# A change to a kernel

A Trainium2 kernel in Tile. Each change is traced through the code before it is run; then its result is given, and at the end why.

## The inputs

From the reference program:

~~~python
D_MODEL = 1024
BATCH = 1
SEQ = 512
DEPTH = 1
N_MEM = 256
N_BRANCH = 3
BRANCH_W = D_MODEL // 2
LRU_BLOCKS = 4
LRU_BLOCK = BRANCH_W // LRU_BLOCKS
CONV_W = 4
LRU_C = 8.0
GLA_HEADS = 4
GLA_DV = BRANCH_W // GLA_HEADS
GLA_DK = GLA_DV // 2
GLA_KW = GLA_HEADS * GLA_DK
GLA_RANK = 16
GLA_TAU = 16.0
GLA_CHUNK = 64
S5_GROUP = 16
S5_GROUPS = BRANCH_W // S5_GROUP
S5_STATE = 64
XA_HEADS = 4
XA_HD = D_MODEL // XA_HEADS
D_FF = -(-8 * D_MODEL // (3 * 256)) * 256
DN_ALPHA = (2 * DEPTH) ** 0.25
DN_BETA = (8 * DEPTH) ** -0.25
LN_EPS = 1e-5
IN_SIZES = (BRANCH_W, BRANCH_W,
            GLA_KW, GLA_KW, BRANCH_W,
            BRANCH_W, GLA_RANK,
            BRANCH_W,
            N_BRANCH * D_MODEL)
D_IN = sum(IN_SIZES)
IN_SPLITS = tuple(int(s) for s in np.cumsum(IN_SIZES)[:-1])
kernel_name = 'hybrid_rglru_gla_s5_deepnorm'
_first_inputs = setup_inputs
_narrow_inputs = setup_inputs
~~~

The reference program's inputs, by name, type and shape:

~~~text
x: float32 [1, 512, 1024]
mem: float32 [1, 256, 1024]
ln_in_g: float32 [1024]
ln_in_b: float32 [1024]
w_in: float32 [1, 1024, 6160]
b_in: float32 [1, 6160]
lru_conv_w: float32 [1, 4, 512]
lru_conv_b: float32 [1, 512]
lru_w_a: float32 [1, 4, 128, 128]
lru_b_a: float32 [1, 512]
lru_w_i: float32 [1, 4, 128, 128]
lru_b_i: float32 [1, 512]
lru_lambda: float32 [1, 512]
gla_w_lr: float32 [1, 16, 256]
gla_b_lr: float32 [1, 256]
gla_norm_g: float32 [1, 128]
s5_lam_re: float32 [1, 32, 64]
s5_lam_im: float32 [1, 32, 64]
s5_log_dt: float32 [1, 32]
s5_b_re: float32 [1, 32, 64, 16]
s5_b_im: float32 [1, 32, 64, 16]
s5_c_re: float32 [1, 32, 16, 64]
s5_c_im: float32 [1, 32, 16, 64]
s5_d: float32 [1, 512]
s5_w_glu: float32 [1, 512, 512]
s5_b_glu: float32 [1, 512]
w_branch: float32 [1, 3, 512, 1024]
w_mix_out: float32 [1, 1024, 1024]
ln1_g: float32 [1, 1024]
ln1_b: float32 [1, 1024]
xa_w_q: float32 [1, 1024, 1024]
xa_w_kv: float32 [1, 1024, 2048]
xa_w_o: float32 [1, 1024, 1024]
ln2_g: float32 [1, 1024]
ln2_b: float32 [1, 1024]
ffn_w_gu: float32 [1, 1024, 5632]
ffn_w_down: float32 [1, 2816, 1024]
ln3_g: float32 [1, 1024]
ln3_b: float32 [1, 1024]
~~~

## The kernel

This version passes the check below. Parts that the changes do not touch are left out, as marked.

~~~python
import math
from contextlib import ExitStack
import concourse.bass as bass
import concourse.tile as tile
from concourse import mybir
from concourse._compat import with_exitstack
from concourse.masks import make_identity
F32 = mybir.dt.float32
F32R = mybir.dt.float32r
U8 = mybir.dt.uint8
AF = mybir.ActivationFunctionType
ALU = mybir.AluOpType
AX = mybir.AxisListType
P = 128
D = 1024
SEQ = 512
NMEM = 256
KD = D // P
FF = 2816
KF = FF // P
NT = SEQ // P
ALPHA = 2.0 ** 0.25
EPS = 1e-5
COLS = {}
# ... lines 25 to 28 left out
    COLS[_name] = _n
    _n += _w
NCOL = _n
NBUF_RAW = 5
NBUF_W = 4
AHEAD = 2
DMA_AHEAD = 5
NHEAP = 68
@with_exitstack
def hybrid_kernel(ctx: ExitStack, tc: tile.TileContext, I, out, dbg=None):
    nc = tc.nc
    const = ctx.enter_context(tc.tile_pool(name="const", bufs=1))
    rawp = ctx.enter_context(tc.tile_pool(name="raw", bufs=NBUF_RAW))
    wp = ctx.enter_context(tc.tile_pool(name="wp", bufs=NBUF_W))
    heap = ctx.enter_context(tc.tile_pool(name="heap", bufs=NHEAP))
    big = ctx.enter_context(tc.tile_pool(name="big", bufs=2))
    small = ctx.enter_context(tc.tile_pool(name="small", bufs=8))
    psp = ctx.enter_context(tc.tile_pool(name="ps", bufs=8, space=bass.MemoryType.PSUM))
    drp = ctx.enter_context(tc.tile_pool(name="dr", bufs=1, space=bass.MemoryType.DRAM))
    ctx.enter_context(tc.manual_schedule())
    uid = [0]
    def nm(s):
        uid[0] += 1
        return f"{s}{uid[0]}"
    def H(s, dt=F32):
        return heap.tile([P, 512], dt, tag="h", name=nm(s))
    def S(s, n):
        return small.tile([P, 32], F32, tag="s", name=nm(s))[:, :n]
    def PS(s):
        return psp.tile([P, 512], F32, tag="ps", name=nm(s))
    V, A, G, T = nc.vector, nc.scalar, nc.gpsimd, nc.tensor
    def split(hi, lo, src):
        A.activation(hi, src, AF.Copy)
        V.tensor_tensor(lo, src, hi.bitcast(F32), ALU.subtract)
    def hilo(s, src):
        hi, lo = H(s, F32R), H(s, F32R)
        split(hi, lo, src)
        return hi, lo
    def tap(name, ap, idx=None):
        if dbg is not None and name in dbg:
            d = dbg[name] if idx is None else dbg[name][idx]
            nc.sync.dma_start(d, ap)
    order = []
    def add(name, n, size=1024):
        for i in range(n):
            order.append((name, i, size))
    add("w_xk", 8)
    add("w_u", 4)
    add("w_s", 4)
    add("w_g", 4)
    add("w_qk", 4)
    add("w_lr", 1, 128)
    for n in ("a", "c", "b"):
        for f in range(KD):
            order.append(("w_gate" + n, f, 1024))
            if f % 2 == 0:
                order.append(("w_br" + n, f // 2, 1024))
        if n == "a":
            add("w_v", 4)
            add("w_og", 4)
            add("w_glu", 2)
    add("w_mix", 8)
    add("w_xv", 8)
    add("w_xq", 8)
    add("w_xo", 8)
    add("w_gu", 2 * KF)
    add("w_dn", KF)
    raws, splits = {}, {}
    st = {"dma": 0, "split": 0}
    def dma_to(n):
        while st["dma"] < min(n, len(order)):
            i = st["dma"]
            name, j, size = order[i]
            raws[i] = rawp.tile([P, 1024], F32, tag="raw", name=nm("raw"))
            nc.sync.dma_start(raws[i][:, :size], I[name][j])
            st["dma"] += 1
    def split_to(n):
        while st["split"] < min(n, len(order)):
            i = st["split"]
            dma_to(i + 1)
            size = order[i][2]
            hi = wp.tile([P, 1024], F32R, tag="hi", name=nm("whi"))
            lo = wp.tile([P, 1024], F32R, tag="lo", name=nm("wlo"))
            r = raws.pop(i)
            split(hi[:, :size], lo[:, :size], r[:, :size])
            splits[i] = (hi, lo)
            st["split"] += 1
    nxt = [0]
    def take(name, ahead=AHEAD):
        i = nxt[0]
        assert order[i][0] == name, (order[i], name)
        nxt[0] += 1
        split_to(i + 1 + ahead)
        dma_to(st["split"] + DMA_AHEAD)
        return splits.pop(i)
    bg = []
    def slot(budget=3000.0, only=None):
        b = budget
        for e in list(bg):
            if e[1] > 0:
                e[1] -= 1
        for e in list(bg):
            while e in bg and b > 0 and e[1] == 0:
                try:
                    c = next(e[0])
                    if c < 0:
                        e[1] = int(-c)
                    else:
                        b -= c
                except StopIteration:
                    bg.remove(e)
    def start_bg(gen):
        e = [gen, 0]
        bg.append(e)
        return e
    def finish(e):
        while e in bg:
            try:
                next(e[0])
            except StopIteration:
                bg.remove(e)
    def finish_all(*es):
        while any(e in bg for e in es):
            for e in es:
                if e in bg:
                    try:
                        next(e[0])
                    except StopIteration:
                        bg.remove(e)
    def mm3(ps, w, x, first, last):
        T.matmul(ps, lhsT=w[0], rhs=x[0], start=first, stop=False)
        T.matmul(ps, lhsT=w[0], rhs=x[1], start=False, stop=False)
        T.matmul(ps, lhsT=w[1], rhs=x[0], start=False, stop=last)
    def cut(pair, *idx):
        return pair[0][idx], pair[1][idx]
    ALL = slice(None)
    def wstat(ps, unit, act, nk=KD, k0=0, cols=slice(0, SEQ)):
        for k in range(nk):
            s = slice((k0 + k) * P, (k0 + k + 1) * P)
            mm3(ps[:, cols], cut(unit, ALL, s), cut(act[k], ALL, cols), k == 0, k == nk - 1)
    ident = const.tile([P, P], F32, name="ident")
    pc = const.tile([P, NCOL], F32, name="pc")
    mh = const.tile([P, 16], F32, name="mh")
    smask = const.tile([P, SEQ], F32, name="smask")
    cmask = const.tile([P, P], U8, name="cmask")
    one = const.tile([P, 1], F32, name="one")
    wlr2 = const.tile([16, 256], F32, name="wlr2")
    gbh = const.tile([P, 24], F32, name="gbh")
    lrsp = const.tile([P, 8], F32, name="lrsp")
    def col(name, i=0, n=1):
        c = COLS[name] + i
        return pc[:, c:c + n]
    def ln_params(j):
        g, b = [], []
        for c in range(2):
            for lst, row in ((g, 2 * j), (b, 2 * j + 1)):
                t = H("lnp")
                A.dma_start(t, I["lnp"][row:row + 1, c * 512:(c + 1) * 512].partition_broadcast(P))
                lst.append(t)
        return g, b
    def ln_stats(r):
        bs = S("bs", 12)
        for c in range(2):
            V.bn_stats(bs[:, 6 * c:6 * c + 6], r[c])
        return bs
    def ln_apply(r, bs, gb):
        mv, rs = S("mv", 2), S("rs", 1)
        V.bn_aggr(mv, bs.rearrange("p (a b) -> p a b", b=6))
        V.tensor_scalar(rs, mv[:, 1:2], EPS, None, ALU.add)
        G.tensor_tensor(rs, rs, mh[:, 0:1], ALU.pow)
        h = []
        for c in range(2):
            t, o = H("lt"), H("lh")
            V.scalar_tensor_tensor(t, r[c], mv[:, 0:1], gb[0][c], ALU.subtract, ALU.mult)
            V.scalar_tensor_tensor(o, t, rs, gb[1][c], ALU.mult, ALU.add)
            h.append(o)
        return h
    def ln_T(h, t, hT):
        for c in range(2):
            ps = PS("tp")
            for i in range(4):
                T.transpose(ps[:, i * P:(i + 1) * P], h[c][:, i * P:(i + 1) * P], ident)
            for i in range(4):
                k = 4 * c + i
                src, dst = ps[:, i * P:(i + 1) * P], slice(t * P, (t + 1) * P)
                split(hT[k][0][:, dst], hT[k][1][:, dst], src)
    def new_T(s):
        return [(H(s + "h", F32R), H(s + "l", F32R)) for _ in range(KD)]
    mraw = [H("mraw") for _ in range(4)]
    for c in range(4):
        nc.sync.dma_start(mraw[c], I["memT"][:, c * 512:(c + 1) * 512])
    x = []
    for t in range(NT):
        x.append([H("x"), H("x")])
        for c in range(2):
            A.dma_start(x[t][c], I["x"][t * P:(t + 1) * P, c * 512:(c + 1) * 512])
    A.dma_start(pc, I["pcol"])
    gb = ln_params(0)
    A.dma_start(wlr2, I["wlr2"])
    make_identity(nc, ident)
    V.memset(mh, -0.5)
    V.memset(one, 1.0)
    G.memset(smask, 1.0)
    G.memset(smask.rearrange("p (c j) -> p c j", j=64)[:, :, 0:1], 0.0)
    memT = []
    for c in range(4):
        hl = hilo("memT", mraw[c])
        for k in range(2):
            memT.append(cut(hl, ALL, slice(k * 256, (k + 1) * 256)))
    h0T = new_T("h0T")
    h0 = []
    def ln_in():
        for t in range(NT):
            bs = ln_stats(x[t])
            yield 1200
            h = ln_apply(x[t], bs, gb)
            h0.append(h)
            yield 2400
            ln_T(h, t, h0T)
            yield 1200
    e = start_bg(ln_in())
    kT = []
    for f in range(8):
        w = take("w_xk")
        if f % 2 == 0:
            ps = PS("kT")
        for k in range(KD):
            mm3(ps[:, (f % 2) * 256:(f % 2) * 256 + 256], cut(w, ALL, slice(k * P, (k + 1) * P)), memT[k],
                k == 0, k == KD - 1)
        if f % 2 == 1:
            t = H("kT")
            A.activation(t, ps, AF.Copy)
            kT.append(t)
        slot(3000)
    finish(e)
    h0d = drp.tile([SEQ, D], F32, name="h0d")
    for t in range(NT):
        for c in range(2):
            G.dma_start(h0d[t * P:(t + 1) * P, c * 512:(c + 1) * 512], h0[t][c])
            tap("h0", h0[t][c], (slice(t * P, (t + 1) * P), slice(c * 512, (c + 1) * 512)))
    del x, gb, h0, mraw
    V.tensor_scalar(gbh, col("gate", 0, 24), 0.5, None, ALU.mult)
    def lru_sp():
        lam = col("lam", 0, 4)
        t0, t1, t2, z, z2, acc = (S("sp", 4) for _ in range(6))
        V.tensor_scalar(t0, lam, -1.0, None, ALU.mult)
        V.tensor_tensor(t1, lam, t0, ALU.max)
        A.activation(t1, t1, AF.Exp, scale=-1.0)
        V.tensor_scalar(t2, t1, 2.0, None, ALU.add)
        V.reciprocal(t2, t2)
        V.tensor_tensor(z, t1, t2, ALU.mult)
        V.tensor_tensor(z2, z, z, ALU.mult)
        V.memset(acc, 1.0 / 17.0)
        for n in (15, 13, 11, 9, 7, 5, 3, 1):
            V.tensor_tensor(acc, acc, z2, ALU.mult)
            V.tensor_scalar(acc, acc, 1.0 / n, None, ALU.add)
        V.tensor_tensor(acc, acc, z, ALU.mult)
        V.tensor_scalar(t0, t0, 0.0, None, ALU.max)
        V.scalar_tensor_tensor(t0, acc, 2.0, t0, ALU.mult, ALU.add)
        V.tensor_scalar(lrsp[:, 0:4], t0, -8.0, None, ALU.mult)
        V.tensor_scalar(lrsp[:, 4:8], t0, 4.0, None, ALU.mult)
        yield 3000
    ya = {}
    ug, gg = [], []
    def lru():
        yield from lru_sp()
        uc = []
        wa = [H("wa"), H("wi")]
        A.dma_start(wa[0], I["lru_wa"])
        A.dma_start(wa[1], I["lru_wi"])
        for b in range(4):
            o = H("uc")
            V.tensor_scalar(o, ug[b], col("cw", 12 + b), col("cb", b), ALU.mult, ALU.add)
            yield 300
            for s in range(1, 4):
                V.scalar_tensor_tensor(o[:, s:], ug[b][:, :SEQ - s], col("cw", 4 * (3 - s) + b), o[:, s:],
                                       ALU.mult, ALU.add)
                yield 600
            uc.append(o)
        ug.clear()
        yield -1
        r, iu = [], []
        for b in range(4):
            for kind in range(2):
                ps = PS("lg")
                T.matmul(ps, lhsT=wa[kind][:, b * P:(b + 1) * P], rhs=uc[b], start=True, stop=True)
                o = H("lgs")
                A.activation(o, ps, AF.Sigmoid, bias=col("bi" if kind else "ba", b))
                if kind == 0:
                    r.append(o)
                else:
                    V.tensor_tensor(o, o, uc[b], ALU.mult)
                    iu.append(o)
                    yield 600
        a, m = [], []
        for b in range(4):
            ea, th = H("ea"), H("th")
            A.activation(ea, r[b], AF.Exp, scale=lrsp[:, b:b + 1])
            A.activation(th, r[b], AF.Tanh, scale=lrsp[:, 4 + b:5 + b])
            V.scalar_tensor_tensor(th, ea, 1.0, th, ALU.add, ALU.mult)
            V.scalar_tensor_tensor(ea, th, 2.0, th, ALU.subtract, ALU.mult)
            V.tensor_scalar(th, th, -1.0, 1.0, ALU.mult, ALU.add)
            a.append(th)
            m.append(ea)
            yield 1500
        r.clear()
        yield -1
        for b in range(4):
            A.activation(m[b], m[b], AF.Sqrt, scale=-1.0)
            V.tensor_tensor(iu[b], iu[b], m[b], ALU.mult)
            V.tensor_tensor_scan(m[b], a[b], iu[b], 0.0, ALU.mult, ALU.add)
            tap("lru_h", m[b], b)
            yield 1800
        while len(gg) < 4:
            yield -1
        for b in range(4):
            V.tensor_tensor(m[b], m[b], gg[b], ALU.mult)
            tap("ya", m[b], b)
            ya[b] = hilo("ya", m[b])
            yield 1200
        gg.clear()
# ... lines 350 to 352 left out
    def s5_prep(R):
        bc = [H("bc"), H("bc")]
        for c in range(2):
            A.dma_start(bc[c], I["s5bc"][:, c * 512:(c + 1) * 512])
        bre = bc[0][:, 0:256].rearrange("p (t c) -> p t c", c=16)
        bim = bc[0][:, 256:512].rearrange("p (t c) -> p t c", c=16)
        cre = bc[1][:, 0:256].rearrange("p (t c) -> p t c", c=16)
        cim = bc[1][:, 256:512].rearrange("p (t c) -> p t c", c=16)
        lre, lim, ldt = col("lre", 0, 16), col("lim", 0, 16), col("ldt", 0, 16)
        w = H("s5w")
        n = [0]
        def t16():
            n[0] += 1
            return w[:, (n[0] - 1) * 16:n[0] * 16]
        def mul(o, a, b):
            V.tensor_tensor(o, a, b, ALU.mult)
        def cmul(ore, oim, ar, ai, br, bi, tmp):
            mul(ore, ar, br)
            mul(tmp, ai, bi)
            V.tensor_tensor(ore, ore, tmp, ALU.subtract)
            mul(oim, ar, bi)
            mul(tmp, ai, br)
            V.tensor_tensor(oim, oim, tmp, ALU.add)
        ee, dt, mag, th, kk, r, cs, sn, tmp = (t16() for _ in range(9))
# ... lines 377 to 392 left out
        A.activation(cs, r, AF.Sin, scale=0.5)
# ... lines 394 to 412 left out
        bb, ncim = H("bb"), H("ncim")
# ... lines 414 to 418 left out
        def bcast(a):
            return a.unsqueeze(2).to_broadcast(sh)
# ... lines 421 to 452 left out
        for _ in range(3):
# ... lines 454 to 476 left out
        R.update(bb=(bbr, bbi), c=(cre, cim), nci=nci, bz=bz, pr=pr, pi=pi, pe=(per, pei), ph=ph, mag8=mag)
    s5t = {}
    def s5a():
        R = {}
# ... lines 481 to 487 left out
        def over_c(a):
            return a.rearrange("p d t -> p t d").unsqueeze(3).to_broadcast(sh)
        for q in range(4):
# ... lines 491 to 537 left out
            gx = big.tile([P, 1032], F32, tag="gx", name=nm("gx"), bufs=1)
# ... lines 539 to 545 left out
            gd = drp.tile([P, 1024], F32, name=f"gd{q}")
            G.dma_start(gd, gx[:, 0:1024])
            Tz = big.tile([P, 1024], F32, tag="tz", name=nm("Tz"))
# ... lines 549 to 551 left out
    def s5b():
        s5t["Y"] = []
        for q in range(4):
            while q not in s5t or len(us) <= q:
                yield -1
            R = s5t["R"]
            Et, Cr, Ci, Tz = s5t.pop(q)
            ts = slice(4 * q, 4 * q + 4)
            U = H("U")
# ... lines 561 to 618 left out
            yd = drp.tile([P, 512], F32, name=f"yd{q}")
# ... lines 620 to 632 left out
    def gla():
# ... lines 634 to 637 left out
        G.memset(mf[0:64, 64:128], 0.0)
        V.tensor_scalar(cmask, mf[:, 0:P], 0.5, None, ALU.is_gt)
        ng = H("ng")
        A.dma_start(ng[:, 0:P], I["gla_g"].partition_broadcast(P))
        yield 200
        lf = []
        pss = []
        for i in range(2):
            ps = PS("xf")
            T.matmul(ps, lhsT=wlr2[:, i * P:(i + 1) * P], rhs=lrt[0][0:16, :], start=True, stop=True)
            ax, mn = H("ax"), H("mn")
            A.activation(ax, ps, AF.Abs, bias=col("blr", i))
            V.tensor_scalar(mn, ps, col("blr", i), 0.0, ALU.add, ALU.min)
            pss.append((ax, mn))
            yield 600
        for i in range(2):
            ax, mn = pss[i]
            A.activation(ax, ax, AF.Exp, scale=-1.0)
        for i in range(2):
# ... lines 657 to 695 left out
        ke.clear()
        while len(vt) < NT:
            yield -1
        Sp = [[H("Sp"), H("Sp")] for _ in range(2)]
        for i in range(2):
            V.memset(Sp[i][0][:, 0:P], 0.0)
        ps2 = [[PS("dS"), PS("dS")] for _ in range(2)]
        for i in range(2):
            for par in range(2):
                rows = slice(64 * par, 64 * par + 64)
                for t in range(NT):
                    if 2 * t + par == 7:
                        continue
                    for e in range(2):
                        h = 2 * i + e
                        T.matmul(ps2[i][par][64 * e:64 * e + 64, t * P:(t + 1) * P],
                                 lhsT=keT[i][rows, t * P + 64 * e:t * P + 64 * e + 64],
                                 rhs=vt[t][rows, h * P:(h + 1) * P], start=True, stop=True)
            yield 1
        for c in range(7):
            for i in range(2):
                nx = Sp[i][(c + 1) // 4][:, ((c + 1) % 4) * P:((c + 1) % 4 + 1) * P]
                V.scalar_tensor_tensor(nx, Sp[i][c // 4][:, (c % 4) * P:(c % 4 + 1) * P], dec[i][:, c:c + 1],
                                       ps2[i][c % 2][:, (c // 2) * P:(c // 2 + 1) * P], ALU.mult, ALU.add)
            yield 400
        yield -1
        keT.clear()
        while len(ogt) < NT:
            yield -1
        oT = []
        att = [H("att"), H("att")]
        for a in att:
            G.memset(a, 0.0)
        for tp in range(2):
            for par in range(2):
                ps = PS("att")
                rows = slice(64 * par, 64 * par + 64)
                for t2 in range(2):
                    for i in range(2):
# ... lines 735 to 756 left out
            for t2 in range(2):
# ... lines 758 to 772 left out
                yield 1500
                oT.append(o)
        vt.clear()
        ogt.clear()
        yield -1
        for h in range(4):
            ps = PS("ybT")
            for t in range(NT):
                T.transpose(ps[:, t * P:(t + 1) * P], oT[t][:, h * P:(h + 1) * P], ident)
            yb[h] = hilo("yb", ps)
            yield 1200
    e_lru = e_s5 = None
    for f in range(4):
        w = take("w_u")
        ps = PS("u")
        wstat(ps, w, h0T)
        o = H("u")
        A.activation(o, ps, AF.Identity, bias=col("u", f))
        ug.append(o)
        slot()
    e_lru = start_bg(lru())
    e_s5a = start_bg(s5a())
    e_s5 = start_bg(s5b())
    for f in range(4):
        w = take("w_s")
        ps = PS("us")
        wstat(ps, w, h0T)
        o = H("us")
        A.activation(o.rearrange("p (j c) -> p c j", j=8), ps.rearrange("p (c j) -> p c j", j=8),
                     AF.Identity, bias=col("s", f))
        ud = drp.tile([P, 512], F32, name=f"ud{f}")
        G.dma_start(ud, o)
        us.append(ud)
        slot()
    for f in range(4):
        w = take("w_g")
        ps = PS("g")
        wstat(ps, w, h0T)
        o = H("g")
        A.activation(o, ps, AF.Gelu_apprx_tanh, bias=col("g", f))
        gg.append(o)
        slot()
    for f in range(4):
        w = take("w_qk")
        ps = PS("qk")
        wstat(ps, w, h0T)
        o = H("qk")
        A.activation(o, ps, AF.Identity, bias=col("q", f))
        qk.append(o)
        slot()
    w = take("w_lr")
    ps = PS("lr")
    for k in range(KD):
        mm3(ps[0:16, :], cut(w, ALL, slice(16 * k, 16 * k + 16)), h0T[k], k == 0, k == KD - 1)
    o = H("lr")
    A.activation(o[0:16, :], ps[0:16, :], AF.Identity, bias=col("lr")[0:16])
    lrt.append(o)
    e_gla = start_bg(gla())
    slot()
    def vog():
        for which in range(2):
            bb = H("bvo")
            A.dma_start(bb, I["bvog"][which:which + 1, :].partition_broadcast(P))
            pss = [PS("vo") for _ in range(NT)]
            for un in range(4):
                w = take("w_og" if which else "w_v")
                for kk in range(2):
                    k = 2 * un + kk
                    for t in range(NT):
                        mm3(pss[t], cut(h0T[k], ALL, slice(t * P, (t + 1) * P)), cut(w, ALL, slice(kk * 512, kk * 512 + 512)),
                            k == 0, k == KD - 1)
                if un < 3:
                    slot()
            for t in range(NT):
                o = H("vo")
                V.tensor_tensor(o, pss[t], bb, ALU.add)
                if which == 0:
                    vt.append(o)
                else:
                    A.activation(o, o, AF.Silu)
                    ogt.append(o)
            slot()
    M = [None] * KD
    mT = [None] * KD
    def glu():
        pss = []
        zs = [hilo("z", t) for t in z]
        for un in range(2):
# ... lines 861 to 876 left out
    for bi, n in enumerate(("a", "c", "b")):
# ... lines 878 to 887 left out
        for f in range(KD):
# ... lines 889 to 902 left out
            if bi == 0:
                M[f] = th
                V.scalar_tensor_tensor(thv, thv, 1.0, src, ALU.add, ALU.mult)
            else:
                V.scalar_tensor_tensor(thv, thv, 1.0, src, ALU.add, ALU.mult)
                V.tensor_tensor(M[f], M[f], th, ALU.add)
            if bi == 2:
# ... lines 910 to 913 left out
                M[f] = None
                mT[f] = (hi, lo)
            slot()
        y.clear()
    del h0T
    def proj_ln(name, actT, nk, hres, lnj, outT, final=False, kick=None):
        nu = nk // 2
        first = [PS("p0") for _ in range(NT)]
        for un in range(nu):
            w = take(name)
            for kk in range(2):
                k = 2 * un + kk
                for t in range(NT):
                    mm3(first[t], cut(actT[k], ALL, slice(t * P, (t + 1) * P)),
                        cut(w, ALL, slice(kk * 512, kk * 512 + 512)), k == 0, k == nk - 1)
            slot()
            if un == 0:
                gb = ln_params(lnj)
        r = [[None, None] for _ in range(NT)]
        bss = [S("bs", 12) for _ in range(NT)]
        def half(t, c, ps):
            V.scalar_tensor_tensor(hres[t][c], hres[t][c], ALPHA, ps, ALU.mult, ALU.add)
            V.bn_stats(bss[t][:, 6 * c:6 * c + 6], hres[t][c])
        second = None
        last = min(4, nu)
        second = [PS("p1") for _ in range(NT)]
        for un in range(nu - last):
            w = take(name)
            for kk in range(2):
                k = 2 * un + kk
                for t in range(NT):
                    mm3(second[t], cut(actT[k], ALL, slice(t * P, (t + 1) * P)),
                        cut(w, ALL, slice(kk * 512, kk * 512 + 512)), k == 0, False)
            if un < NT:
                half(un, 0, first[un])
            slot()
        for t in range(min(nu - last, NT), NT):
            half(t, 0, first[t])
        ws = []
        for un in range(last):
            ws.append(take(name, min(AHEAD, NBUF_W - 1 - un)))
        hout = []
        for t in range(NT):
            for un in range(last):
                for kk in range(2):
                    k = 2 * (nu - last + un) + kk
                    mm3(second[t], cut(actT[k], ALL, slice(t * P, (t + 1) * P)),
                        cut(ws[un], ALL, slice(kk * 512, kk * 512 + 512)), k == 0, k == nk - 1)
                if t == NT - 1:
                    split_to(nxt[0] + min(AHEAD, NBUF_W - last + un + 1))
            half(t, 1, second[t])
            h = ln_apply(hres[t], bss[t], gb)
            hout.append(h)
            if final:
                for c in range(2):
                    nc.sync.dma_start(out[t * P:(t + 1) * P, c * 512:(c + 1) * 512], h[c])
            elif t > 0:
                ln_T(hout[t - 1], t - 1, outT)
            slot()
        if not final:
            if kick is not None:
                kick()
            ln_T(hout[NT - 1], NT - 1, outT)
        return hout
    def load_res(d):
        res = []
        for t in range(NT):
            res.append([H("res"), H("res")])
            for c in range(2):
                G.dma_start(res[t][c], d[t * P:(t + 1) * P, c * 512:(c + 1) * 512])
        return res
    hres = load_res(h0d)
    h1T = new_T("h1T")
    mraw = [H("mraw") for _ in range(4)]
    for c in range(4):
        nc.sync.dma_start(mraw[c], I["memT"][:, c * 512:(c + 1) * 512])
    vx = []
    def xv():
        memT = []
        for c in range(4):
            hl = hilo("memT", mraw[c])
            for k in range(2):
                memT.append(cut(hl, ALL, slice(k * 256, (k + 1) * 256)))
        for half in range(2):
            pss = [PS("xv"), PS("xv")]
            for un in range(4):
                w = take("w_xv")
                for kk in range(2):
                    k = 2 * un + kk
                    for m in range(2):
                        mm3(pss[m], cut(memT[k], ALL, slice(m * P, (m + 1) * P)),
                            cut(w, ALL, slice(kk * 512, kk * 512 + 512)), k == 0, k == KD - 1)
            vx.append([hilo("vx", pss[m]) for m in range(2)])
    h1 = proj_ln("w_mix", mT, KD, hres, 1, h1T, kick=xv)
    for t in range(NT):
        for c in range(2):
            tap("h1", h1[t][c], (slice(t * P, (t + 1) * P), slice(c * 512, (c + 1) * 512)))
    del mT, hres, mraw
    kx = [hilo("kx", kT[i]) for i in range(4)]
    kT.clear()
    oT = [None] * KD
    def head(h, qh):
        sc = [PS("sc"), PS("sc")]
        for t in range(NT):
            for dd in range(2):
                f = 2 * h + dd
                mm3(sc[t // 2][:, (t % 2) * 256:(t % 2) * 256 + 256],
                    cut(qh[dd], ALL, slice(t * P, (t + 1) * P)),
                    cut(kx[f // 2], ALL, slice((f % 2) * 256, (f % 2) * 256 + 256)), dd == 0, dd == 1)
        mx, sm = S("mx", 4), S("sm", 4)
        pp = [H("pp"), H("pp")]
        for b in range(2):
            V.tensor_reduce(mx[:, 2 * b:2 * b + 2], sc[b].rearrange("p (t m) -> p t m", m=256), AX.X, ALU.max)
        V.tensor_scalar(mx, mx, -1.0 / 16.0, None, ALU.mult)
        for t in range(NT):
            A.activation(pp[t // 2][:, (t % 2) * 256:(t % 2) * 256 + 256], sc[t // 2][:, (t % 2) * 256:(t % 2) * 256 + 256],
                         AF.Exp, bias=mx[:, t:t + 1], scale=1.0 / 16.0, accum_out=sm[:, t:t + 1])
        V.reciprocal(sm, sm)
        for t in range(NT):
            v = pp[t // 2][:, (t % 2) * 256:(t % 2) * 256 + 256]
            V.tensor_scalar(v, v, sm[:, t:t + 1], None, ALU.mult)
        yield 1500
        pT = []
        for m in range(2):
            ps = PS("pT")
            for t in range(NT):
                o = (t % 2) * 256 + m * P
                T.transpose(ps[:, t * P:(t + 1) * P], pp[t // 2][:, o:o + P], ident)
            pT.append(hilo("pT", ps))
        yield 1500
        for dd in range(2):
            ps = PS("ox")
            for m in range(2):
                o = (h % 2) * 256 + dd * P
                mm3(ps, cut(vx[h // 2][m], ALL, slice(o, o + P)), pT[m], m == 0, m == 1)
            oT[2 * h + dd] = hilo("oT", ps)
        yield 1000
    gens = []
    def heads_step():
        for g in list(gens):
            try:
                next(g)
            except StopIteration:
                gens.remove(g)
    for h in range(4):
        qh = []
        for dd in range(2):
            w = take("w_xq")
            ps = PS("xq")
            wstat(ps, w, h1T)
            qh.append(hilo("xq", ps))
            heads_step()
        gens.append(head(h, qh))
        if h == 3:
            while gens:
                heads_step()
    del h1T, kx, vx
    h2T = new_T("h2T")
    h2 = proj_ln("w_xo", oT, KD, h1, 2, h2T)
    for t in range(NT):
        for c in range(2):
            tap("h2", h2[t][c], (slice(t * P, (t + 1) * P), slice(c * 512, (c + 1) * 512)))
    del oT, h1
    h2d = drp.tile([SEQ, D], F32, name="h2d")
    for t in range(NT):
        for c in range(2):
            G.dma_start(h2d[t * P:(t + 1) * P, c * 512:(c + 1) * 512], h2[t][c])
    del h2
    act = [None] * KF
    late = []
    for f in range(KF):
        w = take("w_gu")
        ps = PS("fg")
        wstat(ps, w, h2T)
        s = H("sl")
        A.activation(s, ps, AF.Silu)
        w = take("w_gu")
        ps = PS("fu")
        wstat(ps, w, h2T)
        V.tensor_tensor(s, s, ps, ALU.mult)
        if f < KF - 4:
            act[f] = hilo("act", s)
        else:
            late.append((f, s))
        slot()
    del h2T
    for f, s in late:
        act[f] = hilo("act", s)
    hres = load_res(h2d)
    proj_ln("w_dn", act, KF, hres, 3, None, final=True)
    assert nxt[0] == len(order)
def _layout(inputs):
    import numpy as np
    a = {k: np.asarray(v) for k, v in inputs.items()}
    f32 = np.float32
    def ws(w, per):
        k, n = w.shape
        t = w.reshape(k // P, P, n // per, per // P, P).transpose(2, 1, 3, 0, 4)
        return np.ascontiguousarray(t).reshape(n // per, P, -1)
    def ts(w):
        k, n = w.shape
        t = w.reshape(k // 256, 2, P, n // 512, 512).transpose(3, 0, 2, 1, 4)
        return np.ascontiguousarray(t).reshape(-1, P, 1024)
    def pcols(v):
        return v.reshape(-1, P).T
# ... lines 1119 to 1145 left out
    pcol = [pcols(bi[0:512]), pcols(bi[512:1024]), pcols(bi[1024:1280]), pcols(bi[1280:1536]),
            pcols(bi[2576:3088]), lr, pcols(bi[3088:]), pcols(a["lru_conv_w"][0].reshape(-1)),
            pcols(a["lru_conv_b"][0]), pcols(a["lru_b_a"][0]), pcols(a["lru_b_i"][0]),
            pcols(a["lru_lambda"][0]), pcols(a["gla_b_lr"][0]), pcols(a["s5_d"][0]), pcols(a["s5_b_glu"][0]),
            pcols(a["s5_lam_re"][0].reshape(-1)), pcols(a["s5_lam_im"][0].reshape(-1)), pcols(ldt)]
# ... lines 1151 to 1156 left out
    o["lnp"] = np.ascontiguousarray(np.stack([
        a["ln_in_g"], a["ln_in_b"], a["ln1_g"][0], a["ln1_b"][0],
        a["ln2_g"][0], a["ln2_b"][0], a["ln3_g"][0], a["ln3_b"][0]]))
    def st(v):
        return v.reshape(16, P, 16).transpose(1, 0, 2).reshape(P, 256)
    o["s5bc"] = np.ascontiguousarray(np.concatenate(
# ... lines 1163 to 1165 left out
def kernel(**inputs):
# ... lines 1167 to 1171 left out
    aps = {k: nc.dram_tensor(f"in_{k}", v.shape, mybir.dt.from_np(v.dtype), kind="ExternalInput").ap()
           for k, v in arrays.items()}
    out = nc.dram_tensor("out_0", (SEQ, D), F32, kind="ExternalOutput").ap()
# ... lines 1175 to 1179 left out
~~~

## The check

Each version is built for the chip and then run in the instruction-level simulator with its race detector on. The run must end, and the outputs must be finite and agree with the reference within bounds. A version can fail by a data race, a semaphore race, a deadlock, NaN or inf, wrong values, a read of memory that it has not written, or a refusal by the build. The simulator fills memory that was never written with NaN and refuses most reads of bytes that still belong to an earlier tile. Tile gives a tile its slot at its first write; tiles of one tag take their slots in the order in which the code first writes them, while other ready work may be reordered; a deadlock over slots is found when the kernel is built. The race detector takes semaphore waits and drains, with what follows from them, as order. Queue order serves between TensorE's matmuls and transposes, except in the row-tile case below; on another engine it does not order a compute instruction's write after an earlier compute instruction's read, whatever the distance. It also counts as data races, when nothing orders them, two engines on one PSUM bank and 32-partition quadrant, reads included; two matmuls from different row tiles of one tiling mode into one bank and quadrant; and two Pool instructions in which different Q7 cores both read or both write the same 16 partitions, the cores being counted from each operand's start partition. A wait on an engine's compute instruction covers its earlier compute instructions. Most reads of SBUF or PSUM bytes last written under another tensor's name are refused, padding included.

## Change 1, to the kernel above

~~~diff
--- before.py
+++ after.py
@@ -29,11 +29,12 @@
     COLS[_name] = _n
     _n += _w
 NCOL = _n
-NBUF_RAW = 5
+NBUF_RAW = 6
+NK32 = 8
 NBUF_W = 4
 AHEAD = 2
-DMA_AHEAD = 5
-NHEAP = 68
+DMA_AHEAD = 3
+NHEAP = 67
 @with_exitstack
 def hybrid_kernel(ctx: ExitStack, tc: tile.TileContext, I, out, dbg=None):
     nc = tc.nc
@@ -73,8 +74,8 @@
         for i in range(n):
             order.append((name, i, size))
     add("w_xk", 8)
+    add("w_s", 4)
     add("w_u", 4)
-    add("w_s", 4)
     add("w_g", 4)
     add("w_qk", 4)
     add("w_lr", 1, 128)
@@ -106,6 +107,9 @@
         while st["split"] < min(n, len(order)):
             i = st["split"]
             dma_to(i + 1)
+            if i < NK32:
+                st["split"] += 1
+                continue
             size = order[i][2]
             hi = wp.tile([P, 1024], F32R, tag="hi", name=nm("whi"))
             lo = wp.tile([P, 1024], F32R, tag="lo", name=nm("wlo"))
@@ -119,8 +123,8 @@
         assert order[i][0] == name, (order[i], name)
         nxt[0] += 1
         split_to(i + 1 + ahead)
-        dma_to(st["split"] + DMA_AHEAD)
-        return splits.pop(i)
+        dma_to(min(st["split"], i + 1 + AHEAD) + DMA_AHEAD)
+        return raws.pop(i) if i < NK32 else splits.pop(i)
     bg = []
     def slot(budget=3000.0, only=None):
         b = budget
@@ -183,7 +187,7 @@
         for c in range(2):
             for lst, row in ((g, 2 * j), (b, 2 * j + 1)):
                 t = H("lnp")
-                A.dma_start(t, I["lnp"][row:row + 1, c * 512:(c + 1) * 512].partition_broadcast(P))
+                G.dma_start(t, I["lnp"][row:row + 1, c * 512:(c + 1) * 512].partition_broadcast(P))
                 lst.append(t)
         return g, b
     def ln_stats(r):
@@ -215,46 +219,63 @@
     def new_T(s):
         return [(H(s + "h", F32R), H(s + "l", F32R)) for _ in range(KD)]
     mraw = [H("mraw") for _ in range(4)]
+    x = [[H("x"), H("x")] for _ in range(NT)]
+    gb = ([H("lnp"), H("lnp")], [H("lnp"), H("lnp")])
+    def load_x(t, eng):
+        for c in range(2):
+            eng.dma_start(x[t][c], I["x"][t * P:(t + 1) * P, c * 512:(c + 1) * 512])
+    load_x(0, A)
     for c in range(4):
         nc.sync.dma_start(mraw[c], I["memT"][:, c * 512:(c + 1) * 512])
-    x = []
-    for t in range(NT):
-        x.append([H("x"), H("x")])
-        for c in range(2):
-            A.dma_start(x[t][c], I["x"][t * P:(t + 1) * P, c * 512:(c + 1) * 512])
-    A.dma_start(pc, I["pcol"])
-    gb = ln_params(0)
-    A.dma_start(wlr2, I["wlr2"])
+        if c == 0:
+            dma_to(1)
+    for c in range(2):
+        for j in range(2):
+            G.dma_start(gb[j][c], I["lnp"][j:j + 1, c * 512:(c + 1) * 512].partition_broadcast(P))
+    dma_to(2)
+    for t in range(1, NT):
+        load_x(t, nc.sync)
+        dma_to(2 + t)
     make_identity(nc, ident)
     V.memset(mh, -0.5)
     V.memset(one, 1.0)
+    nc.sync.dma_start(pc, I["pcol"])
+    nc.sync.dma_start(wlr2, I["wlr2"])
     G.memset(smask, 1.0)
     G.memset(smask.rearrange("p (c j) -> p c j", j=64)[:, :, 0:1], 0.0)
-    memT = []
+    memF, memT = [], []
     for c in range(4):
-        hl = hilo("memT", mraw[c])
         for k in range(2):
-            memT.append(cut(hl, ALL, slice(k * 256, (k + 1) * 256)))
+            memF.append(mraw[c][:, k * 256:(k + 1) * 256])
+    if NK32 < 8:
+        for c in range(4):
+            hl = hilo("memT", mraw[c])
+            for k in range(2):
+                memT.append(cut(hl, ALL, slice(k * 256, (k + 1) * 256)))
     h0T = new_T("h0T")
     h0 = []
     def ln_in():
         for t in range(NT):
             bs = ln_stats(x[t])
-            yield 1200
             h = ln_apply(x[t], bs, gb)
             h0.append(h)
-            yield 2400
+            yield 3600
             ln_T(h, t, h0T)
-            yield 1200
+            yield 1600
     e = start_bg(ln_in())
+    slot(3000)
     kT = []
     for f in range(8):
         w = take("w_xk")
         if f % 2 == 0:
             ps = PS("kT")
+        o = ps[:, (f % 2) * 256:(f % 2) * 256 + 256]
         for k in range(KD):
-            mm3(ps[:, (f % 2) * 256:(f % 2) * 256 + 256], cut(w, ALL, slice(k * P, (k + 1) * P)), memT[k],
-                k == 0, k == KD - 1)
+            ks = slice(k * P, (k + 1) * P)
+            if f < NK32:
+                T.matmul(o, lhsT=w[:, ks], rhs=memF[k], start=(k == 0), stop=(k == KD - 1))
+            else:
+                mm3(o, cut(w, ALL, ks), memT[k], k == 0, k == KD - 1)
         if f % 2 == 1:
             t = H("kT")
             A.activation(t, ps, AF.Copy)
@@ -266,7 +287,7 @@
         for c in range(2):
             G.dma_start(h0d[t * P:(t + 1) * P, c * 512:(c + 1) * 512], h0[t][c])
             tap("h0", h0[t][c], (slice(t * P, (t + 1) * P), slice(c * 512, (c + 1) * 512)))
-    del x, gb, h0, mraw
+    del x, gb, h0, mraw, memF, memT
     V.tensor_scalar(gbh, col("gate", 0, 24), 0.5, None, ALU.mult)
     def lru_sp():
         lam = col("lam", 0, 4)
@@ -294,8 +315,8 @@
         yield from lru_sp()
         uc = []
         wa = [H("wa"), H("wi")]
-        A.dma_start(wa[0], I["lru_wa"])
-        A.dma_start(wa[1], I["lru_wi"])
+        nc.sync.dma_start(wa[0], I["lru_wa"])
+        nc.sync.dma_start(wa[1], I["lru_wi"])
         for b in range(4):
             o = H("uc")
             V.tensor_scalar(o, ug[b], col("cw", 12 + b), col("cb", b), ALU.mult, ALU.add)
@@ -353,7 +374,7 @@
     def s5_prep(R):
         bc = [H("bc"), H("bc")]
         for c in range(2):
-            A.dma_start(bc[c], I["s5bc"][:, c * 512:(c + 1) * 512])
+            nc.sync.dma_start(bc[c], I["s5bc"][:, c * 512:(c + 1) * 512])
         bre = bc[0][:, 0:256].rearrange("p (t c) -> p t c", c=16)
         bim = bc[0][:, 256:512].rearrange("p (t c) -> p t c", c=16)
         cre = bc[1][:, 0:256].rearrange("p (t c) -> p t c", c=16)
@@ -638,7 +659,7 @@
         G.memset(mf[0:64, 64:128], 0.0)
         V.tensor_scalar(cmask, mf[:, 0:P], 0.5, None, ALU.is_gt)
         ng = H("ng")
-        A.dma_start(ng[:, 0:P], I["gla_g"].partition_broadcast(P))
+        nc.sync.dma_start(ng[:, 0:P], I["gla_g"].partition_broadcast(P))
         yield 200
         lf = []
         pss = []
@@ -699,8 +720,8 @@
         Sp = [[H("Sp"), H("Sp")] for _ in range(2)]
         for i in range(2):
             V.memset(Sp[i][0][:, 0:P], 0.0)
-        ps2 = [[PS("dS"), PS("dS")] for _ in range(2)]
         for i in range(2):
+            ps2 = [PS("dS"), PS("dS")]
             for par in range(2):
                 rows = slice(64 * par, 64 * par + 64)
                 for t in range(NT):
@@ -708,17 +729,15 @@
                         continue
                     for e in range(2):
                         h = 2 * i + e
-                        T.matmul(ps2[i][par][64 * e:64 * e + 64, t * P:(t + 1) * P],
+                        T.matmul(ps2[par][64 * e:64 * e + 64, t * P:(t + 1) * P],
                                  lhsT=keT[i][rows, t * P + 64 * e:t * P + 64 * e + 64],
                                  rhs=vt[t][rows, h * P:(h + 1) * P], start=True, stop=True)
-            yield 1
-        for c in range(7):
-            for i in range(2):
+            for c in range(7):
                 nx = Sp[i][(c + 1) // 4][:, ((c + 1) % 4) * P:((c + 1) % 4 + 1) * P]
                 V.scalar_tensor_tensor(nx, Sp[i][c // 4][:, (c % 4) * P:(c % 4 + 1) * P], dec[i][:, c:c + 1],
-                                       ps2[i][c % 2][:, (c // 2) * P:(c // 2 + 1) * P], ALU.mult, ALU.add)
-            yield 400
-        yield -1
+                                       ps2[c % 2][:, (c // 2) * P:(c // 2 + 1) * P], ALU.mult, ALU.add)
+            yield 1500
+            yield -1
         keT.clear()
         while len(ogt) < NT:
             yield -1
@@ -782,15 +801,6 @@
             yb[h] = hilo("yb", ps)
             yield 1200
     e_lru = e_s5 = None
-    for f in range(4):
-        w = take("w_u")
-        ps = PS("u")
-        wstat(ps, w, h0T)
-        o = H("u")
-        A.activation(o, ps, AF.Identity, bias=col("u", f))
-        ug.append(o)
-        slot()
-    e_lru = start_bg(lru())
     e_s5a = start_bg(s5a())
     e_s5 = start_bg(s5b())
     for f in range(4):
@@ -804,6 +814,16 @@
         G.dma_start(ud, o)
         us.append(ud)
         slot()
+    for f in range(4):
+        w = take("w_u")
+        ps = PS("u")
+        wstat(ps, w, h0T)
+        o = H("u")
+        A.activation(o, ps, AF.Identity, bias=col("u", f))
+        ug.append(o)
+        slot()
+    e_lru = start_bg(lru())
+    bg.insert(0, bg.pop())
     for f in range(4):
         w = take("w_g")
         ps = PS("g")
@@ -832,7 +852,7 @@
     def vog():
         for which in range(2):
             bb = H("bvo")
-            A.dma_start(bb, I["bvog"][which:which + 1, :].partition_broadcast(P))
+            nc.sync.dma_start(bb, I["bvog"][which:which + 1, :].partition_broadcast(P))
             pss = [PS("vo") for _ in range(NT)]
             for un in range(4):
                 w = take("w_og" if which else "w_v")
@@ -916,65 +936,65 @@
             slot()
         y.clear()
     del h0T
-    def proj_ln(name, actT, nk, hres, lnj, outT, final=False, kick=None):
+    def proj_ln(name, actT, nk, hres, lnj, outT, final=False, need=None):
         nu = nk // 2
-        first = [PS("p0") for _ in range(NT)]
-        for un in range(nu):
-            w = take(name)
+        last = min(4, nu)
+        def part(pss, un, w, ts, stop):
             for kk in range(2):
                 k = 2 * un + kk
-                for t in range(NT):
-                    mm3(first[t], cut(actT[k], ALL, slice(t * P, (t + 1) * P)),
-                        cut(w, ALL, slice(kk * 512, kk * 512 + 512)), k == 0, k == nk - 1)
-            slot()
-            if un == 0:
-                gb = ln_params(lnj)
-        r = [[None, None] for _ in range(NT)]
+                for t in ts:
+                    mm3(pss[t], cut(actT[k], ALL, slice(t * P, (t + 1) * P)),
+                        cut(w, ALL, slice(kk * 512, kk * 512 + 512)), k == 0, stop and k == nk - 1)
         bss = [S("bs", 12) for _ in range(NT)]
         def half(t, c, ps):
             V.scalar_tensor_tensor(hres[t][c], hres[t][c], ALPHA, ps, ALU.mult, ALU.add)
             V.bn_stats(bss[t][:, 6 * c:6 * c + 6], hres[t][c])
-        second = None
-        last = min(4, nu)
+        first = [PS("p0") for _ in range(NT)]
+        for un in range(nu):
+            w = take(name)
+            if need is not None:
+                need(un)
+            part(first, un, w, range(NT), True)
+            if un == 0:
+                gb = ln_params(lnj)
+            slot()
         second = [PS("p1") for _ in range(NT)]
+        done = 0
         for un in range(nu - last):
             w = take(name)
-            for kk in range(2):
-                k = 2 * un + kk
-                for t in range(NT):
-                    mm3(second[t], cut(actT[k], ALL, slice(t * P, (t + 1) * P)),
-                        cut(w, ALL, slice(kk * 512, kk * 512 + 512)), k == 0, False)
-            if un < NT:
-                half(un, 0, first[un])
+            part(second, un, w, range(NT), False)
+            if done < NT:
+                half(done, 0, first[done])
+                done += 1
             slot()
-        for t in range(min(nu - last, NT), NT):
-            half(t, 0, first[t])
-        ws = []
-        for un in range(last):
-            ws.append(take(name, min(AHEAD, NBUF_W - 1 - un)))
-        hout = []
-        for t in range(NT):
-            for un in range(last):
-                for kk in range(2):
-                    k = 2 * (nu - last + un) + kk
-                    mm3(second[t], cut(actT[k], ALL, slice(t * P, (t + 1) * P)),
-                        cut(ws[un], ALL, slice(kk * 512, kk * 512 + 512)), k == 0, k == nk - 1)
-                if t == NT - 1:
-                    split_to(nxt[0] + min(AHEAD, NBUF_W - last + un + 1))
-            half(t, 1, second[t])
+        ws = [take(name, min(AHEAD, NBUF_W - 1 - un)) for un in range(last)]
+        hout, es = [None] * NT, []
+        def tile_gen(t):
             h = ln_apply(hres[t], bss[t], gb)
-            hout.append(h)
+            hout[t] = h
             if final:
                 for c in range(2):
                     nc.sync.dma_start(out[t * P:(t + 1) * P, c * 512:(c + 1) * 512], h[c])
-            elif t > 0:
-                ln_T(hout[t - 1], t - 1, outT)
-            slot()
-        if not final:
-            if kick is not None:
-                kick()
-            ln_T(hout[NT - 1], NT - 1, outT)
-        return hout
+                return
+            yield 2400
+            yield -1
+            ln_T(h, t, outT)
+            yield 1600
+        for t in range(NT):
+            for un in range(last):
+                part(second, nu - last + un, ws[un], [t], True)
+                if t == NT - 1:
+                    split_to(nxt[0] + min(AHEAD, NBUF_W - last + un + 1))
+            if done <= t:
+                half(t, 0, first[t])
+                done += 1
+            half(t, 1, second[t])
+            if t + 1 < NT and done <= t + 1:
+                half(t + 1, 0, first[t + 1])
+                done += 1
+            es.append(start_bg(tile_gen(t)))
+            slot(6000)
+        return hout, es
     def load_res(d):
         res = []
         for t in range(NT):
@@ -988,12 +1008,14 @@
     for c in range(4):
         nc.sync.dma_start(mraw[c], I["memT"][:, c * 512:(c + 1) * 512])
     vx = []
-    def xv():
-        memT = []
+    memT = []
+    def mem_split():
         for c in range(4):
             hl = hilo("memT", mraw[c])
             for k in range(2):
                 memT.append(cut(hl, ALL, slice(k * 256, (k + 1) * 256)))
+            yield 600
+    def xv():
         for half in range(2):
             pss = [PS("xv"), PS("xv")]
             for un in range(4):
@@ -1003,12 +1025,17 @@
                     for m in range(2):
                         mm3(pss[m], cut(memT[k], ALL, slice(m * P, (m + 1) * P)),
                             cut(w, ALL, slice(kk * 512, kk * 512 + 512)), k == 0, k == KD - 1)
+                slot(4000)
             vx.append([hilo("vx", pss[m]) for m in range(2)])
-    h1 = proj_ln("w_mix", mT, KD, hres, 1, h1T, kick=xv)
+    e_mem = start_bg(mem_split())
+    h1, es = proj_ln("w_mix", mT, KD, hres, 1, h1T)
+    finish(e_mem)
+    xv()
+    finish_all(*es)
     for t in range(NT):
         for c in range(2):
             tap("h1", h1[t][c], (slice(t * P, (t + 1) * P), slice(c * 512, (c + 1) * 512)))
-    del mT, hres, mraw
+    del mT, hres, mraw, memT
     kx = [hilo("kx", kT[i]) for i in range(4)]
     kT.clear()
     oT = [None] * KD
@@ -1022,6 +1049,7 @@
                     cut(kx[f // 2], ALL, slice((f % 2) * 256, (f % 2) * 256 + 256)), dd == 0, dd == 1)
         mx, sm = S("mx", 4), S("sm", 4)
         pp = [H("pp"), H("pp")]
+        yield 100
         for b in range(2):
             V.tensor_reduce(mx[:, 2 * b:2 * b + 2], sc[b].rearrange("p (t m) -> p t m", m=256), AX.X, ALU.max)
         V.tensor_scalar(mx, mx, -1.0 / 16.0, None, ALU.mult)
@@ -1033,6 +1061,7 @@
             v = pp[t // 2][:, (t % 2) * 256:(t % 2) * 256 + 256]
             V.tensor_scalar(v, v, sm[:, t:t + 1], None, ALU.mult)
         yield 1500
+        yield -1
         pT = []
         for m in range(2):
             ps = PS("pT")
@@ -1041,6 +1070,7 @@
                 T.transpose(ps[:, t * P:(t + 1) * P], pp[t // 2][:, o:o + P], ident)
             pT.append(hilo("pT", ps))
         yield 1500
+        yield -1
         for dd in range(2):
             ps = PS("ox")
             for m in range(2):
@@ -1048,13 +1078,7 @@
                 mm3(ps, cut(vx[h // 2][m], ALL, slice(o, o + P)), pT[m], m == 0, m == 1)
             oT[2 * h + dd] = hilo("oT", ps)
         yield 1000
-    gens = []
-    def heads_step():
-        for g in list(gens):
-            try:
-                next(g)
-            except StopIteration:
-                gens.remove(g)
+    eh = []
     for h in range(4):
         qh = []
         for dd in range(2):
@@ -1062,18 +1086,28 @@
             ps = PS("xq")
             wstat(ps, w, h1T)
             qh.append(hilo("xq", ps))
-            heads_step()
-        gens.append(head(h, qh))
-        if h == 3:
-            while gens:
-                heads_step()
-    del h1T, kx, vx
+            slot(4000)
+        eh.append(start_bg(head(h, qh)))
+    def need_head(un):
+        finish(eh[un])
     h2T = new_T("h2T")
-    h2 = proj_ln("w_xo", oT, KD, h1, 2, h2T)
+    h2, es = proj_ln("w_xo", oT, KD, h1, 2, h2T, need=need_head)
+    finish_all(es[0], es[1])
+    pre = []
+    for i in range(4):
+        w = take("w_gu", NBUF_W - 1 - i)
+        ps = PS("f0")
+        wstat(ps, w, h2T, cols=slice(0, 256))
+        pre.append((w, ps))
+        slot(6000)
+    finish_all(*es)
+    for w, ps in pre:
+        wstat(ps, w, h2T, cols=slice(256, 512))
+    pre = [ps for w, ps in pre]
     for t in range(NT):
         for c in range(2):
             tap("h2", h2[t][c], (slice(t * P, (t + 1) * P), slice(c * 512, (c + 1) * 512)))
-    del oT, h1
+    del h1T, kx, vx, oT, h1
     h2d = drp.tile([SEQ, D], F32, name="h2d")
     for t in range(NT):
         for c in range(2):
@@ -1082,14 +1116,20 @@
     act = [None] * KF
     late = []
     for f in range(KF):
-        w = take("w_gu")
-        ps = PS("fg")
-        wstat(ps, w, h2T)
+        if pre:
+            ps, ps2 = pre.pop(0), pre.pop(0)
+        else:
+            w = take("w_gu")
+            ps = PS("fg")
+            wstat(ps, w, h2T)
+            ps2 = None
         s = H("sl")
         A.activation(s, ps, AF.Silu)
-        w = take("w_gu")
-        ps = PS("fu")
-        wstat(ps, w, h2T)
+        if ps2 is None:
+            w = take("w_gu")
+            ps2 = PS("fu")
+            wstat(ps2, w, h2T)
+        ps = ps2
         V.tensor_tensor(s, s, ps, ALU.mult)
         if f < KF - 4:
             act[f] = hilo("act", s)
@@ -1100,7 +1140,8 @@
     for f, s in late:
         act[f] = hilo("act", s)
     hres = load_res(h2d)
-    proj_ln("w_dn", act, KF, hres, 3, None, final=True)
+    hout, es = proj_ln("w_dn", act, KF, hres, 3, None, final=True)
+    finish_all(*es)
     assert nxt[0] == len(order)
 def _layout(inputs):
     import numpy as np
~~~

### Trace

1. The hunks, in order:
 - Constants: raw slots 5→6, `DMA_AHEAD` 5→3, heap slots 68→67, new `NK32 = 8`.
 - `order`: `w_s` before `w_u`.
 - `split_to`/`take`: units 0..7 are handed over as raw F32 tiles.
 - `ln_params`: DMA moved to the Pool queue.
 - Start: `x`, `gb`, `mraw`, `pc`, `wlr2` loads reordered; `memF` views; fp32 `kT` matmuls.
 - `ln_in`: merged yields. `lru`, `s5_prep`, `gla`, `vog`: DMAs moved to sync.
 - `gla`: two `dS` banks per `i` instead of four.
 - Main part: the `w_s` loop runs first, and `lru` goes to the front of `bg`.
 - `proj_ln`: rewritten with `tile_gen`, `part` and `need`.
 - Memory split, heads: now in background generators; `xv` is still called directly and now calls `slot(4000)`.
 - `pre`: four `w_gu` banks filled in two column halves. The FFN loop takes them.

2. Space. raw 6·4096=24576, wp 8·4096=32768, heap 67·2048=137216, small 8·128=1024, `gx` 4128, `tz` 8192: 207904 bytes. For `pc`, the printed `pcol` gives 41 columns through the gates, then cw 16, cb/ba/bi/lam 16, blr 2, d 4, glu 4 (two `w_glu` units cover 512 by 512), and 48 for S5: 131 columns, 524 bytes, 544 padded. Constants: 512+544+64+2048+128+32+1024+96+32=4480. The total is 212384 against about 212,800, leaving about 400 bytes. The growth is 2048. A further `big` tag could sit in the left-out part of s5a; no printed line shows one, so the sum fits as printed.

3. Raw ring. Does a popped raw tile get overwritten before its matmuls? The start issues DMAs 0..4. `take` 0 runs `split_to(3)`, which only counts, then `dma_to(min(3,3)+3)` = 6: units 0..5 in six slots. `take` 3 reaches unit 8, which shares the slot of unit 2, whose matmuls are written earlier. `take` 7 runs `split_to(10)`; unit 8 was already split at `take` 6, so unit 9 is split now. Then `dma_to(13)` brings unit 12 into the slot of unit 6 or unit 8, whichever is released first. `take` 8 brings unit 13 into the slot of one of units 6 to 9, after `f=7` has been emitted. No raw tile is wanted while seven are live.

4. fp32 matmul: `T.matmul(o, lhsT=w[:, ks], rhs=memF[k], ...)`. Both operands are F32 in SBUF with K=128, as in the F32 `wa`/`uc` matmul; N=256 here. `w` is a tile rather than a pair, and `cut` is not called on it. `memF[2c+k]` is columns k·256 of `mraw[c]`, the old `memT` order. Each bank holds two groups. The second `start` clears bits and leaves data, and the first group is finished by then. Values hold.

5. Start order. `slot(3000)` runs `ln_stats`/`ln_apply` for t=0. They read `x[0]` (A DMA), `gb` (Pool DMAs, rows 0 and 1 = gain and bias) and `mh` (`V.memset` above). `ident` is made before any `ln_T`. `pc` is first read at `gbh`, after its DMA. `del ... memF, memT` names exist, since `memT = []` is assigned even with `NK32` 8.

6. Could a sync DMA waiting for a heap slot block weights that its slot depends on? The slot's earlier users precede it in program order, and the weights they need are earlier on the same queue. Every dependency points backwards, so moving queues adds no cycle.

7. `gla`. For i=0, matmuls write `ps2[0]` (rows 0..63) and `ps2[1]` (rows 64..127), so different row tiles keep different banks. c=0..6 reads `ps2[c % 2]` columns c//2: c=6 reads par 0, t=3, which is written; the skipped par 1, t=3 would be c=7. i=1 gets fresh tiles, and slot reuse waits on the Vector reads. PSUM use falls from four banks to two.

8. Reordered u/s. `order` and the loops agree: s, u, g. `s5b` waits on `len(us) <= q`. `lru` starts after four `ug` tiles. `bg.insert(0, bg.pop())` moves the entry just appended.

9. `proj_ln` for `w_mix`: nu=4, last=4, so `range(0)` skips the middle loop and `done`=0. t=0: `second[0]` is filled, `half(0,0)`, `half(0,1)`, `half(1,0)`, done=2. t=1: `done <= 1` is false, `half(1,1)`, `half(2,0)`. t=3: done=4, `half(3,1)`. Every statistics half precedes `ln_apply`, because `tile_gen(t)` starts afterwards. Banks: four `first` plus one `second`, then falling as `tp` is added. For `w_dn`, nu=11, the middle loop runs seven trips: 8 banks at un=0, with no generator using PSUM, then `done` reaches 4 (an upper guard stops it).
 Small slots: four `bs`, plus `mv` and `rs`, gives six of eight.

10. wp ring at `ws`: ahead 2,2,1,0 holds exactly four units. At t=3, un=0, `split_to(nxt+1)` reuses the slot of `ws[0]`, whose last matmul has just been emitted; un=1 reuses `ws[1]`. In `pre`, ahead 3,2,1,0 makes four units live, the two further slots being those of `ws[2]` and `ws[3]`, already read. At f=2, `take` splits three more units, after the second column halves were emitted. No deadlock.

11. Heads. `oT[2h]` and `oT[2h+1]` must exist before `part(first, h, ...)`. `need(un)` runs `finish(eh[un])` first. Head 3 is started without a slot but is finished by un=3. PSUM: four `first`, two `sc` and one or two others fit in eight. `vx` is complete because `xv()` ran before; `e_mem` was finished before `xv`.

12. `pre`. `finish_all(es[0], es[1])` emits both `ln_T`, writing columns 0..255 of all 16 `h2T` tiles; `wstat(... slice(0, 256))` reads only those. After `finish_all(*es)` columns 256..511 are written and read. The second `start=True` clears bits of a finished half, with no later accumulation there. The tiles are consumed as gate, up, gate, up for f=0,1, matching unit order. `h2` is a list filled through `hout[t] = h`, complete before the `h2d` DMAs.

13. Heap peaks by last access. `w_mix` tail: kT 4, memT 8, gb 4, mT 16, hres+h1 8, h1T 16, temporaries: about 58. Heads: h1T 16, h1 8, kx 8, vx 8, oT 8, qh 4, pT 4: about 56–60. The `w_xo` tail is near 46. FFN: act 36, h2T 16, late 4: 56, and `w_dn`: 44+8+4 plus outputs. The late `del h1T, kx, vx` is suspicious: held until the `del`, these would exceed 67. The build's release depends on a tile's accessors, so the `del` position does not extend the life. The branch phase cannot be totalled: s5_prep, s5a, s5b and glu are partly left out.

14. Weighing. No printed line leads to a failure. The riskiest new access is the early read of `h2T` in `pre`, closed by `finish_all(es[0], es[1])`. Remaining doubts are one fewer heap slot through the partly unseen branch phase and the margin of about 400 bytes. The forecast is that the version passes.

Verdict before the run: it passes the check (chance of passing: 77 in 100).

### Result

The version passed the check.

## Why change 1 passed

A near version deadlocked:

~~~text
DeadlockException: Deadlock detected!
Tile y409_2387 (needed by I-2389, InstMatmult from kernel.py::630) is waiting for a slot of tag 'ps' of pool 'ps' (bufs=8); all of that tag's slots are held by dS397_2313, dS398_2314, dS399_2315, dS400_2316, vo402_2353, vo403_2354, vo404_2355, vo405_2356.
Tile raw475_2786 (needed by I-2787, InstDMACopy from kernel.py::104) is waiting for a slot of tag 'raw' of pool 'raw' (bufs=6); all of that tag's slots are held by raw369_2146, raw383_2251, raw408_2361, raw416_2434, raw422_2473, raw427_2511.
If the tiles on a line above must be live at the same time, raise bufs= for their tag or give some of them another tag.
[cut]
~~~

From that version to this one:

~~~diff
--- before.py
+++ after.py
@@ -721,6 +721,6 @@
         for i in range(2):
             V.memset(Sp[i][0][:, 0:P], 0.0)
-        ps2 = [[PS("dS"), PS("dS")] for _ in range(2)]
         for i in range(2):
+            ps2 = [PS("dS"), PS("dS")]
             for par in range(2):
                 rows = slice(64 * par, 64 * par + 64)
@@ -730,15 +730,13 @@
                     for e in range(2):
                         h = 2 * i + e
-                        T.matmul(ps2[i][par][64 * e:64 * e + 64, t * P:(t + 1) * P],
+                        T.matmul(ps2[par][64 * e:64 * e + 64, t * P:(t + 1) * P],
                                  lhsT=keT[i][rows, t * P + 64 * e:t * P + 64 * e + 64],
                                  rhs=vt[t][rows, h * P:(h + 1) * P], start=True, stop=True)
-            yield 1
-        for c in range(7):
-            for i in range(2):
+            for c in range(7):
                 nx = Sp[i][(c + 1) // 4][:, ((c + 1) % 4) * P:((c + 1) % 4 + 1) * P]
                 V.scalar_tensor_tensor(nx, Sp[i][c // 4][:, (c % 4) * P:(c % 4 + 1) * P], dec[i][:, c:c + 1],
-                                       ps2[i][c % 2][:, (c // 2) * P:(c // 2 + 1) * P], ALU.mult, ALU.add)
-            yield 400
-        yield -1
+                                       ps2[c % 2][:, (c // 2) * P:(c // 2 + 1) * P], ALU.mult, ALU.add)
+            yield 1500
+            yield -1
         keT.clear()
         while len(ogt) < NT:
~~~

The PSUM pool has eight slots. `gla` runs as a background generator, so any bank still unread at a `yield` stays occupied while the main code and other generators ask for banks. `vog` holds four `vo` banks across its `slot()` calls.

In the near version `gla` wrote `ps2 = [[PS("dS"), PS("dS")] for _ in range(2)]`, yielded after the matmuls, and yielded again between the `scalar_tensor_tensor` steps that read them. Its message lists dS397 to dS400 and vo402 to vo405, all eight slots, with y409 waiting. The readers that would free `dS` were likely not yet emitted. y409 is likely a tile of a generator in left-out lines; the second line, about `raw`, is likely a consequence.

Here each `i` takes `ps2 = [PS("dS"), PS("dS")]`, and all seven `c` steps are emitted before `yield 1500`. So no `dS` bank awaits an unwritten reader at a yield, and in the written order at most two `dS` banks are filled and not yet read. In that order, with four `vo` held, two slots remain even while `dS` is live, and four once it is drained.

The deciding rule, that a slot is freed only after its tile's last access, comes from the message and the build's slot rule. The original kernel has the four-bank form too and passes; its `w_u`-first order likely kept the claims apart (not run separately).

On a chip. No chip run of this version is shown, and a pass in the simulator leaves that open.

The trace in hindsight. The pass was reached without weighing the real risk. Step 7 counts "from four banks to two", which is right, but never adds the four `vo` banks or notes that the seven reads now precede the yield. Step 6's "The slot's earlier users precede it in program order" assumes enough slots; the near version's `dS` tiles likely show users emitted later. Step 14 names the `h2T` read as riskiest, a data question, and its slot doubt is the heap, not PSUM. Step 11's PSUM sum is an estimate. The sums of steps 2, 3 and 10 recount correctly. Step 13 rests partly on left-out lines. The pass settles the margin of about 400 bytes and the 67 heap slots.

To carry over. When background generators share a PSUM pool and their order changes, add up at each yield the banks whose readers are not yet emitted, together with those the main code holds, against `bufs`.
